# A change to a kernel

A Trainium2 kernel in raw Bass. Each change is traced through the code before it is run; then its result is given, and at the end why.

## The reference

~~~python
import jax, jax.numpy as jnp
from jax import lax
import numpy as np
D_MODEL = 1024
BATCH = 1
SEQ = 2048
DEPTH = 1
GRID_W = 64
HEAD_DIM = 64
N_Q_HEADS = 8
N_KV_HEADS = 2
Q_PER_KV = N_Q_HEADS // N_KV_HEADS
ATTN_WIDTH = N_Q_HEADS * HEAD_DIM
KV_WIDTH = N_KV_HEADS * HEAD_DIM
N_FOURIER_GROUPS = 4
FOURIER_GROUP_DIM = 128
FOURIER_WIDTH = N_FOURIER_GROUPS * FOURIER_GROUP_DIM
IN_WIDTH = ATTN_WIDTH + 2 * KV_WIDTH + FOURIER_WIDTH + 2 * D_MODEL
ROPE_THETA = 10000.0
ROPE_PAIRS_PER_AXIS = HEAD_DIM // 4
Q_BLOCK = 128
D_FF = 2816
CONV_WIDTH = 3
NORM_EPS = 1e-6
kernel_name = "hybrid_gqa_fnet_convffn_block"
def rms_norm(x, g):
    xf = x.astype(jnp.float32)
    y = xf * lax.rsqrt(jnp.mean(xf * xf, axis=-1, keepdims=True) + NORM_EPS)
    return (y * g.astype(jnp.float32)).astype(x.dtype)
def axial_rope_tables(seq_len):
    rows_count = seq_len // GRID_W
    row = jnp.repeat(jnp.arange(rows_count, dtype=jnp.float32), GRID_W)
    col = jnp.tile(jnp.arange(GRID_W, dtype=jnp.float32), rows_count)
    inv = ROPE_THETA ** (-jnp.arange(ROPE_PAIRS_PER_AXIS, dtype=jnp.float32) / ROPE_PAIRS_PER_AXIS)
    ang = jnp.concatenate([row[:, None] * inv, col[:, None] * inv], axis=-1)
    return jnp.cos(ang), jnp.sin(ang)
def apply_rope(x, cos, sin):
    xf = x.astype(jnp.float32).reshape(*x.shape[:-1], HEAD_DIM // 2, 2)
    x0, x1 = xf[..., 0], xf[..., 1]
    c = cos[None, :, None, :]
    s = sin[None, :, None, :]
    out = jnp.stack([x0 * c - x1 * s, x0 * s + x1 * c], axis=-1).reshape(x.shape)
    return out.astype(x.dtype)
def block_attention(q, k, v):
    B, S = q.shape[0], q.shape[1]
    nb = S // Q_BLOCK
    qb = q.reshape(B, nb, Q_BLOCK, N_KV_HEADS, Q_PER_KV, HEAD_DIM).transpose(1, 0, 2, 3, 4, 5)
    scale = HEAD_DIM ** -0.5
    def one_block(qi):
        s = jnp.einsum('bqkgd,bskd->bkgqs', qi, k, preferred_element_type=jnp.float32) * scale
        p = jax.nn.softmax(s, axis=-1).astype(v.dtype)
        return jnp.einsum('bkgqs,bskd->bqkgd', p, v)
    o = lax.map(one_block, qb)
    return o.transpose(1, 0, 2, 3, 4, 5).reshape(B, S, ATTN_WIDTH)
def fourier_mix(f):
    B, S = f.shape[0], f.shape[1]
    ff = f.astype(jnp.float32).reshape(B, S, N_FOURIER_GROUPS, FOURIER_GROUP_DIM)
    y = jnp.fft.fft2(ff, axes=(1, 3), norm="ortho").real
    return y.reshape(B, S, FOURIER_WIDTH).astype(f.dtype)
def depthwise_conv_centred(u, w, b):
    S = u.shape[1]
    half = CONV_WIDTH // 2
    up = jnp.pad(u, ((0, 0), (half, CONV_WIDTH - 1 - half), (0, 0)))
    y = up[:, 0:S] * w[0]
    for i in range(1, CONV_WIDTH):
        y = y + up[:, i:i + S] * w[i]
    return y + b
def setup_inputs(seed: int = 0) -> dict:
    key = jax.random.key(seed)
    ks = jax.random.split(key, 19)
    L = DEPTH
    def nrm(k, shape, scale):
        return jax.random.normal(k, shape, jnp.float32) * scale
    return {
        "x": nrm(ks[0], (BATCH, SEQ, D_MODEL), 1.0),
        "c": nrm(ks[1], (BATCH, D_MODEL), 1.0),
        "w_ada": nrm(ks[2], (L, D_MODEL, 6 * D_MODEL), 0.5 * D_MODEL ** -0.5),
        "b_ada": nrm(ks[3], (L, 6 * D_MODEL), 0.01),
        "mix_pre_g": 1.0 + nrm(ks[4], (L, D_MODEL), 0.02),
        "w_in": nrm(ks[5], (L, D_MODEL, IN_WIDTH), D_MODEL ** -0.5),
        "q_norm_g": 1.0 + nrm(ks[6], (L, HEAD_DIM), 0.02),
        "k_norm_g": 1.0 + nrm(ks[7], (L, HEAD_DIM), 0.02),
        "b_gate": nrm(ks[8], (L, 2 * D_MODEL), 0.01),
        "w_attn_branch": nrm(ks[9], (L, ATTN_WIDTH, D_MODEL), ATTN_WIDTH ** -0.5),
        "w_fourier_branch": nrm(ks[10], (L, FOURIER_WIDTH, D_MODEL), FOURIER_WIDTH ** -0.5),
        "w_out": nrm(ks[11], (L, D_MODEL, D_MODEL), D_MODEL ** -0.5),
        "mix_post_g": 1.0 + nrm(ks[12], (L, D_MODEL), 0.02),
        "ffn_pre_g": 1.0 + nrm(ks[13], (L, D_MODEL), 0.02),
        "w_up": nrm(ks[14], (L, D_MODEL, 2 * D_FF), D_MODEL ** -0.5),
        "conv_w": nrm(ks[15], (L, CONV_WIDTH, 2 * D_FF), CONV_WIDTH ** -0.5),
        "conv_b": nrm(ks[16], (L, 2 * D_FF), 0.01),
        "w_down": nrm(ks[17], (L, D_FF, D_MODEL), D_FF ** -0.5),
        "ffn_post_g": 1.0 + nrm(ks[18], (L, D_MODEL), 0.02),
    }
def reference(x, c, w_ada, b_ada, mix_pre_g, w_in, q_norm_g, k_norm_g, b_gate,
              w_attn_branch, w_fourier_branch, w_out, mix_post_g, ffn_pre_g,
              w_up, conv_w, conv_b, w_down, ffn_post_g):
    B, S = x.shape[0], x.shape[1]
    cos, sin = axial_rope_tables(S)
    c_act = jax.nn.silu(c)
    o1 = ATTN_WIDTH
    o2 = o1 + KV_WIDTH
    o3 = o2 + KV_WIDTH
    o4 = o3 + FOURIER_WIDTH
    o5 = o4 + D_MODEL
    for l in range(DEPTH):
        mod = (c_act @ w_ada[l] + b_ada[l])[:, None, :]
        shift1, scale1, gate1, shift2, scale2, gate2 = jnp.split(mod, 6, axis=-1)
        h = rms_norm(x, mix_pre_g[l]) * (1.0 + scale1) + shift1
        z = h @ w_in[l]
        q = z[..., :o1].reshape(B, S, N_Q_HEADS, HEAD_DIM)
        k = z[..., o1:o2].reshape(B, S, N_KV_HEADS, HEAD_DIM)
        v = z[..., o2:o3].reshape(B, S, N_KV_HEADS, HEAD_DIM)
        f = z[..., o3:o4]
        g_a = jax.nn.sigmoid(z[..., o4:o5] + b_gate[l, :D_MODEL])
        g_f = jax.nn.sigmoid(z[..., o5:] + b_gate[l, D_MODEL:])
        q = apply_rope(rms_norm(q, q_norm_g[l]), cos, sin)
        k = apply_rope(rms_norm(k, k_norm_g[l]), cos, sin)
        y_attn = block_attention(q, k, v) @ w_attn_branch[l]
        y_four = fourier_mix(f) @ w_fourier_branch[l]
        y = (g_a * y_attn + g_f * y_four) @ w_out[l]
        x = x + gate1 * rms_norm(y, mix_post_g[l])
        h = rms_norm(x, ffn_pre_g[l]) * (1.0 + scale2) + shift2
        u = depthwise_conv_centred(h @ w_up[l], conv_w[l], conv_b[l])
        a, bval = jnp.split(u, 2, axis=-1)
        y = (jax.nn.gelu(a, approximate=True) * bval) @ w_down[l]
        x = x + gate2 * rms_norm(y, ffn_post_g[l])
    return x
_drawn_inputs = setup_inputs
def setup_inputs(seed=0):
    import zlib
    import numpy as np
    out = dict(_drawn_inputs(seed))
    spreads = {}
    factors = {'b_ada': 3.787,
     'mix_pre_g': 8.0,
     'q_norm_g': 8.0,
     'k_norm_g': 8.0,
     'b_gate': 38.752,
     'mix_post_g': 8.0,
     'ffn_pre_g': 19.392,
     'conv_b': 40.302,
     'ffn_post_g': 33.136}
    for name, (base, spread) in spreads.items():
        noise = np.random.default_rng([zlib.crc32(name.encode()), seed]).standard_normal(out[name].shape)
        drawn = base * np.exp(spread * noise) if base else spread * noise
        out[name] = __import__('jax').numpy.asarray(drawn.astype(out[name].dtype))
    for name, factor in factors.items():
        out[name] = (out[name] * factor).astype(out[name].dtype)
    return out
~~~

## The kernel

This version passes the check below. Parts that the changes do not touch are left out, as marked.

~~~python
import math
from contextlib import ExitStack
import numpy as np
import concourse.bass as bass
from concourse import mybir
F32 = mybir.dt.float32
F32R = mybir.dt.float32r
ALU = mybir.AluOpType
ACT = mybir.ActivationFunctionType
AX = mybir.AxisListType
P = 128
D = 1024
# ... lines 13 to 16 left out
NB = S // BLK
HD = 64
NH = 8
NQC = NH * HD // P
NKV = 2
# ... lines 22 to 24 left out
NP = DFF // P
# ... lines 26 to 48 left out
    def sem(self, name):
        handle = self.ctx.enter_context(self.nc.semaphore(f"{self.tag}_{name}"))
        self.sem_nums.append(handle.num)
        return handle
# ... lines 53 to 72 left out
class Ada:
    KINDS = ("shift", "scale", "gate")
    def __init__(self, r, slots, parts, c_act, w_ada, b_cols, b_ada, pre_g, post_g, ones, mod, gate_rows):
# ... lines 76 to 81 left out
        self.gains = r.sb("ada_gains", [P, 2, KD])
# ... lines 83 to 91 left out
    def load_small(self, sp):
        sp.dma_start(self.bias[:], self.b_cols).then_inc(self.s_small, 16)
        sp.dma_start(self.gains[:], self.pre_g).then_inc(self.s_small, 16)
    def load(self, sp, i, first=0, last=KD):
        for k in range(first, last):
            n = KD * i + k
            if n >= self.slots:
                sp.wait_ge(self.s_acc, n - self.slots + 1)
            at = self.parts[i] * D
            sp.dma_start(self.w[:, n % self.slots, :], self.w_ada[k][:, at:at + D]).then_inc(self.s_w[n % self.slots], 16)
    def load_row(self, sp, i):
        part = self.parts[i]
        before = self.gates.index(part)
# ... lines 105 to 112 left out
    def accumulate(self, dve, i):
        for k in range(KD):
# ... lines 115 to 117 left out
            if k == 0:
                if i >= 2:
                    dve.wait_ge(self.s_sum, i - 1)
                dve.tensor_scalar(acc, w, c, None, ALU.mult).then_inc(self.s_acc, 1)
            else:
                dve.wait_ge(self.s_acc, n)
                dve.scalar_tensor_tensor(acc, w, c, acc, ALU.mult, ALU.add).then_inc(self.s_acc, 1)
# ... lines 125 to 138 left out
    def finish(self, dve, i):
# ... lines 140 to 142 left out
        if kind == "gate":
# ... lines 144 to 146 left out
            dve.tensor_tensor(self.row[:], self.brow[:], self.row[:], ALU.mult).then_inc(self.s_fin, 1)
            return
        dve.wait_ge(self.s_small, 32)
        dst = self.mod[:, 2 * j + 1, :] if kind == "shift" else self.col[:]
        dve.tensor_tensor(dst, self.ps_col[:, KD * i:KD * (i + 1)], self.bias[:, part * KD:(part + 1) * KD], ALU.add)\
            .then_inc(self.s_fin, 1)
        if kind == "scale":
            dve.wait_ge(self.s_fin, 2 * i + 1)
            dve.scalar_tensor_tensor(self.mod[:, 2 * j, :], self.col[:], 1.0, self.gains[:, j, :], ALU.add, ALU.mult)\
# ... lines 156 to 158 left out
def norm_phase(nc, tag, x_d, nblocks, ident, scale, shift, hT_hi, hT_lo, make_ada=None, c_d=None, c_act=None):
    TB = BLK // P
    RING = 4
    ON_DVE = (1, 4, 7)
    with Res(nc, tag) as r:
        x = [r.sb(f"x{i}", [P, TB, D]) for i in range(2)]
        junk = r.sb("junk", [P, D], mybir.dt.bfloat16)
        sums, mean, std, rstd = ([r.sb(f"{n}{i}", [P, TB]) for i in range(2)] for n in ("sums", "mean", "std", "rstd"))
# ... lines 167 to 169 left out
        names = ("squares", "mean", "root", "rstd", "scaled", "turned", "full", "hi", "lo_dve", "lo_pool")
        s_sq, s_mean, s_std, s_rstd, s_xn, s_tr, s_full, s_hi, s_lo_dve, s_lo_pool = (r.sem(n) for n in names)
        if make_ada:
            s_c, s_silu = r.sem("c_loaded"), r.sem("silu")
# ... lines 174 to 180 left out
        def low_part(engine, n, done):
            b, k = divmod(n, KD)
            cols = slice(b * BLK, (b + 1) * BLK)
            engine.wait_ge(s_hi, n + 1)
            engine.tensor_tensor(hT_lo[:, k, cols], full[:, n % RING, :], hT_hi[:, k, cols], ALU.subtract).then_inc(done, 1)
        with r.block() as block:
            @block.sync
            def _(sp):
# ... lines 189 to 193 left out
                if make_ada:
                    sp.dma_start(c_raw[:], c_d).then_inc(s_c, 16)
                    ada.load(sp, 0, 0, 4)
                    load_x(0)
                    ada.load(sp, 0, 4)
                    ada.load_small(sp)
                    ada.load(sp, 1)
# ... lines 201 to 205 left out
            def _(act):
                def root(b):
# ... lines 208 to 214 left out
                    act.activation(std[u][:], mean[u][:], ACT.Sqrt).then_inc(s_std, 1)
                if make_ada:
                    act.wait_ge(s_c, 16)
                    act.activation(c_act[:], c_raw[:], ACT.Silu).then_inc(s_silu, 1)
                root(0)
                for b in range(nblocks):
                    if b + 1 < nblocks:
                        root(b + 1)
# ... lines 223 to 232 left out
            def _(dve):
                def scale_rows(b):
                    u = b % 2
                    dve.wait_ge(s_sq, (b + 1) * TB)
                    dve.tensor_scalar(mean[u][:], sums[u][:], 1.0 / D, EPS, ALU.mult, ALU.add).then_inc(s_mean, 1)
                    dve.wait_ge(s_std, b + 1)
                    dve.reciprocal(rstd[u][:], std[u][:]).then_inc(s_rstd, 1)
                    dve.wait_ge(s_rstd, b + 1)
                    for j in range(TB):
                        dve.tensor_scalar(x[u][:, j, :], x[u][:, j, :], rstd[u][:, j:j + 1], None, ALU.mult).then_inc(s_xn, 1)
# ... lines 243 to 280 left out
def f_phase(nc, w_f, hT_hi, hT_lo, f_d, make_ada):
    with Res(nc, "fin") as r:
# ... lines 283 to 289 left out
        s_hi, s_lo, s_mm, s_ev = (r.sem(n) for n in ("hi", "lo", "mm", "ev"))
# ... lines 291 to 293 left out
        with r.block() as block:
            @block.sync
            def _(sp):
                for k in range(KD):
                    if k >= WS:
                        sp.wait_ge(s_lo, k - WS + 1)
                    sp.dma_start(w_st[:, k % WS, :], w_f[k]).then_inc(s_w[k % WS], 16)
                ada.load_small(sp)
                for i in range(4):
                    ada.load(sp, i)
# ... lines 304 to 310 left out
            def _(dve):
                for k in range(KD):
# ... lines 313 to 315 left out
                    dve.tensor_tensor(w_lo[:, k, :], w_st[:, k % WS, :], w_hi[:, k, :], ALU.subtract).then_inc(s_lo, 1)
# ... lines 317 to 324 left out
                        act.wait_ge(s_out[t % 4], 16 * (t // 4))
                    act.activation(out[:, t % 4, :], ps[:, t % 4, :], ACT.Copy).then_inc(s_ev, 1)
                    act.wait_ge(s_ev, t + 1)
                    act.dma_start(f_d[t], out[:, t % 4, :]).then_inc(s_out[t % 4], 16)
            @block.tensor
            def _(pe):
                for t in range(NT):
                    if t in ADA_AT:
                        ada.over_partitions(pe, ADA_AT.index(t))
                    if t >= 4:
                        pe.wait_ge(s_ev, t - 3)
                    for k in range(KD):
                        if t == 0:
                            pe.wait_ge(s_lo, k + 1)
                        cols = slice(t * P, (t + 1) * P)
                        m = product3(pe, ps[:, t % 4, :], hT_hi[:, k, cols], hT_lo[:, k, cols],
                                     w_hi[:, k, :], w_lo[:, k, :], k == 0, k == KD - 1)
                    m.then_inc(s_mm, 1)
def proj_phase(nc, w_z, hT_hi, hT_lo, b_gate, qk_g, rope_cos, rope_sin, swap_d, head_mean_d, ident, f_d, qk_d, gates_d,
               z_d, v_d, m_d):
    NQKV = NQC + 2
    NROPE = NB * (NQC + 1)
    C1, C2, C3 = (math.cos(2 * math.pi * n / N1) for n in (1, 2, 3))
    NV = 53
    PER = 2 * KD // NG
    NC = NQKV + 2 * KD
    NU = NT * NB
    with Res(nc, "proj") as r:
        w_st = r.sb("w_st", [P, 2, KD, P])
        w_hi = [r.sb(f"w_hi{i}", [P, KD, P], F32R) for i in range(2)]
        w_lo = [r.sb(f"w_lo{i}", [P, KD, P], F32R) for i in range(2)]
        out = r.sb("out", [P, NB, BLK])
        side_at = (nc.sbuf_base + 31) // 32 * 32
        side = r.sb("side", [P, 4, S])
        cos, sin = side[:, 0, :], side[:, 1, :]
# ... lines 360 to 366 stand in the diff
        mrow = r.sb("mrow", [P, P], F32R)
        q_hi = [nc.alloc_sbuf_tensor_at(f"proj_q_hi{i}", [P, S], F32R, offset=side_at + (2 + i) * S * 4) for i in range(2)]
        zg, sq, std, rot = (side[:, a, b * 2 * BLK:(b + 1) * 2 * BLK].rearrange("p (s q) -> p s q", s=2)
                            for a in (2, 3) for b in (0, 1))
        z, eo = (side[:, a, :].rearrange("p (n c) -> p n c", n=N1) for a in range(2))
        k_hi = hi_st[:].rearrange("p n c -> p (n c)")
        ps = r.ps("ps", [P, NB, BLK])
        ps_ms = r.ps("ps_ms", [P, 2, BLK])
        ps_sw = r.ps("ps_sw", [P, 2, BLK])
        ps_m = [ps_ms, ps_sw]
        s_c, s_eps = r.sem("consts"), r.sem("eps_written")
# ... lines 378 to 383 stand in the diff
        s_q = [r.sem(f"q_hi_loaded{i}") for i in range(2)]
        s_un, s_mr, s_m2, s_mt, s_mc, s_mst = (
            r.sem(n) for n in ("max_scores", "max_read", "max_of_row", "max_turned", "max_row", "max_stored"))
        s_gst = [r.sem(f"gate_stored{n}") for n in range(NB)]
        s_st = [r.pool_dma_sem(f"rotated_stored{n}") for n in range(NB)]
        STORED = 32 * (NQC + 1)
        units = [[] for _ in range(NB * 2 * KD)]
        FIRST_OF, GROUPS_OF = [NB, 0, 0, 0], [NB * PER - NB, NB * PER, NB * PER, NB * PER - 3]
        for m in range(NG * NU):
            g, i = divmod(m, NU)
            units[NB * PER * g + FIRST_OF[g] + i * GROUPS_OF[g] // NU].append(m)
        with r.block() as block:
            @block.sync
            def _(sp):
                def load(c, u):
# ... lines 399 to 412 stand in the diff
                    sp.dma_start(q_hi[g % 2][:].bitcast(F32), qk_d[0, g]).then_inc(s_q[g % 2], 16)
                def store_gate(j, n):
                    sp.wait_ge(s_out, NB * (j + 1) + n + 1)
                    sp.dma_start(gates_d[n, j], out[:, n, :]).then_inc(s_gst[n], 16)
                def store_v(n):
                    sp.wait_ge(s_v, 4 * (n + 1))
                    for a in range(NKV):
                        sp.dma_start(v_d[a][:, n * BLK:(n + 1) * BLK], v_hl[:, a].bitcast(F32)).then_inc(s_vst, 16)
                sp.wait_ge(s_rot, NROPE)
                load_f(0)
                for n in range(NB):
                    sp.wait_ge(s_st[n], 64)
                load_q(0)
                load_q(1)
                for j in range(2 * KD):
                    g, in_quarter = divmod(j, PER)
                    if NQKV + j + 2 < NC:
                        sp.wait_ge(s_lo, NQKV + j + 1)
                        load(NQKV + j + 2, j % 2)
                    if in_quarter == 0 and g:
                        sp.wait_ge(s_zst, 32 * g)
                        load_f(g)
                        if g + 1 < NG:
                            sp.wait_ge(s_un, NU * g)
                            load_q(g + 1)
                    for n in range(NB):
                        store_gate(j, n)
                        if j == 0:
                            store_v(n)
                    if in_quarter == PER - 1:
                        sp.wait_ge(s_z, 2 * (g + 1))
                        sp.dma_start(z_d[0, g], side[:, 1, :]).then_inc(s_zst, 16)
                        sp.dma_start(z_d[1, g], side[:, 0, :]).then_inc(s_zst, 16)
                sp.wait_ge(s_mc, 1)
                sp.dma_start(m_d.rearrange("h (t q) -> (h t) q", q=P), mrow[:].bitcast(F32)).then_inc(s_mst, 16)
# ... lines 448 to 453 left out
            def _(pool):
                for c in range(NQC + 1):
                    for n in range(NB):
                        cols = slice(n * BLK, (n + 1) * BLK)
                        pool.wait_ge(s_rhi, NB * c + n + 1)
                        pool.dma_start(qk_d[0, c, :, cols], hi_st[:, n, :].bitcast(F32)).then_inc(s_st[n], 16)
                        pool.wait_ge(s_rlo, NB * c + n + 1)
                        pool.dma_start(qk_d[1, c, :, cols], out[:, n, :]).then_inc(s_st[n], 16)
# ... lines 462 to 471 left out
                def scaled(o, c, a):
                    step(pool.tensor_scalar(o, a, c, None, ALU.mult))
# ... lines 474 to 521 left out
                    scaled(w, C1, q3)
                    scaled(t, C3, q1)
                    add(w, w, t)
                    sub(im(7), u, w)
                    add(w, u, w)
                    scaled(im(1), -1.0, w)
                    scaled(w, C3, q3)
                    scaled(t, C1, q1)
                    sub(w, t, w)
                    sub(im(5), v, w)
                    add(w, v, w)
                    scaled(im(3), -1.0, w)
                for group in range(NG):
                    n = 0
                    pool.wait_ge(s_f, 16 * (group + 1))
                    dft_even()
                    dft_odd_re()
                    dft_odd_im()
                    assert n == NV, n
                    pool.tensor_copy(eo.bitcast(F32R), z).then_inc(s_z, 1)
                    pool.wait_ge(s_z, 2 * group + 1)
                    pool.tensor_tensor(z.bitcast(F32R), z, eo.bitcast(F32R), ALU.subtract).then_inc(s_z, 1)
                for n in range(NB):
                    pool.wait_ge(s_st[n], STORED)
            @block.scalar
            def _(act):
                def hi_part(c, i, u):
                    act.wait_ge(s_w[u], 16 * i + 16)
                    act.activation(w_hi[u][:], w_st[:, u, :, :], ACT.Copy).then_inc(s_hi, 1)
                def root(c, n):
                    act.wait_ge(s_ms, 4 * c + n + 1)
                    if c or n >= 2:
                        act.wait_ge(s_rot, 4 * c + n - 1)
                    act.activation(std[:, n % 2, :], ps_ms[:, n % 2, :], ACT.Sqrt, bias=eps[:, 0:1]).then_inc(s_std, 1)
                def rotated_hi(i):
# ... lines 557 to 563 stand in the diff
                        act.wait_ge(s_mm, 4 * c)
                    hi_part(c + 1, (c + 1) // 2, (c + 1) % 2)
                    for n in range(NB):
                        act.wait_ge(s_mm, 4 * c + n + 1)
                        if c or n >= 2:
                            act.wait_ge(s_rot, 4 * c + n - 1)
                        act.activation(zg[:, n % 2, :], ps[:, n, :], ACT.Copy, scale=gains[:, c:c + 1])
                        act.activation(sq[:, n % 2, :], ps[:, n, :], ACT.Square).then_inc(s_zg, 1)
                        if c or n >= 2:
                            rotated_hi(4 * c + n - 2)
                        if n:
                            root(c, n - 1)
                    root(c, NB - 1)
                def next_hi(c):
                    act.wait_ge(s_mm, 4 * c)
                    hi_part(c + 1, (c + 1) // 2, (c + 1) % 2)
                next_hi(NQC + 1)
                rotated_hi(NROPE - 2)
                for n in range(NB):
                    if n == 1:
                        rotated_hi(NROPE - 1)
                    act.wait_ge(s_mm, 4 * (NQC + 1) + n + 1)
                    act.wait_ge(s_st[n], STORED)
                    act.activation(out[:, n, :], ps[:, n, :], ACT.Copy).then_inc(s_out, 1)
                for j in range(2 * KD):
                    if NQKV + j + 1 < NC:
                        next_hi(NQKV + j)
                    for n in range(NB):
                        act.wait_ge(s_mm, 4 * (NQKV + j) + n + 1)
                        if j == 0:
                            act.wait_ge(s_tr, n + 1)
                        else:
                            act.wait_ge(s_gst[n], 16 * j)
                        act.activation(out[:, n, :], ps[:, n, :], ACT.Sigmoid, bias=bg[:, j:j + 1]).then_inc(s_out, 1)
            @block.vector
            def _(dve):
                def lo_part(c, u):
                    dve.wait_ge(s_hi, c + 1)
                    dve.tensor_tensor(w_lo[u][:], w_st[:, u, :, :], w_hi[u][:], ALU.subtract).then_inc(s_lo, 1)
                def rotated_lo(i):
                    dve.wait_ge(s_rhi, i + 1)
                    dve.tensor_tensor(out[:, i % NB, :].bitcast(F32R), out[:, i % NB, :], hi_st[:, i % NB, :],
# ... lines 606 to 628 stand in the diff
                lo_part(NQKV, 0)
                rotated_lo(NROPE - 1)
                def split_v(n):
                    src = ps_sw[:, n % 2, :].rearrange("p (t a d) -> p a t d", a=NKV, d=HD)
                    dve.wait_ge(s_tr, n + 1)
                    if n:
                        dve.wait_ge(s_vst, 16 * NKV * n)
                    at = [v_hl[:, a].rearrange("p (t c) -> p t c", c=P) for a in range(NKV)]
                    for a in range(NKV):
                        dve.tensor_copy(at[a][:, :, 0:HD], src[:, a]).then_inc(s_v, 1)
                    dve.wait_ge(s_v, 4 * n + 2)
                    for a in range(NKV):
                        dve.tensor_tensor(at[a][:, :, HD:P], src[:, a], at[a][:, :, 0:HD], ALU.subtract).then_inc(s_v, 1)
                mx_of = mx.rearrange("p (a t q) -> p a t q", a=2, q=NB)
                def read_max(m):
                    g, i = divmod(m, NU)
                    tile, quarter = divmod(i, NB)
                    dve.wait_ge(s_un, m + 1)
                    if g and i == 0:
                        dve.wait_ge(s_m2, g)
                    dve.tensor_reduce(mx_of[:, :, tile, quarter], ps_m[m % 2][:], AX.X, ALU.max).then_inc(s_mr, 1)
                    if i == NU - 1:
                        dve.wait_ge(s_mr, m + 1)
                        dve.tensor_reduce(mx2[:, 2 * NT * g:2 * NT * (g + 1)], mx.rearrange("p (t q) -> p t q", q=NB), AX.X,
                                          ALU.max).then_inc(s_m2, 1)
                for j in range(2 * KD):
                    for n in range(NB):
                        if n == 1 and NQKV + j + 1 < NC:
                            lo_part(NQKV + j + 1, (j + 1) % 2)
                        for m in units[NB * j + n]:
                            read_max(m)
                        if j == 0:
                            split_v(n)
                dve.wait_ge(s_mt, 1)
                dve.tensor_scalar(mrow[:], ps_ms[:, 0, 0:P], -1.0, None, ALU.mult).then_inc(s_mc, 1)
            @block.tensor
            def _(pe):
                def block_products(n, u, between=()):
                    for k in range(KD):
                        m = product3(pe, ps[:, n, :], w_hi[u][:, k, :], w_lo[u][:, k, :],
                                     hT_hi[:, k, n * BLK:(n + 1) * BLK], hT_lo[:, k, n * BLK:(n + 1) * BLK],
                                     k == 0, k == KD - 1)
                        if k == KD - 1:
                            m.then_inc(s_mm, 1)
                        for i, unit in enumerate(between):
                            if (i // 2 + 1) * KD // ((len(between) + 1) // 2) == k + 1:
# ... lines 675 to 685 stand in the diff
                    for n in range(NB):
                        if c:
                            pe.wait_ge(s_zg, 4 * (c - 1) + n + 1)
                        if c <= NQC and n >= 2:
                            rope_products(c, n - 2)
                        if c and n < 2:
                            rope_products(c - 1, n + 2)
                        block_products(n, c % 2)
                def turn_v(n):
                    pe.wait_ge(s_out, n + 1)
                    if n < 2:
                        pe.wait_ge(s_rot, NROPE)
                    else:
                        pe.wait_ge(s_v, 4 * (n - 1))
                    for t in range(BLK // P):
                        m = pe.transpose(ps_sw[:, n % 2, t * P:(t + 1) * P], out[:, n, t * P:(t + 1) * P], ident[:])
                    m.then_inc(s_tr, 1)
                def max_scores(m):
                    g, i = divmod(m, NU)
                    tile, quarter = divmod(i, NB)
                    if i == 0:
                        pe.wait_ge(s_q[g % 2], 16 * (g // 2 + 1))
                    if m == 0:
                        pe.wait_ge(s_rot, NROPE)
                        pe.wait_ge(s_rhi, NROPE)
                    if m == 1:
                        pe.wait_ge(s_v, 4 * NB)
                    if m >= 2:
                        pe.wait_ge(s_mr, m - 1)
                    for a in range(2):
                        rows = slice(a * HD, (a + 1) * HD)
                        q = pe.matmul(ps_m[m % 2][:, a, :], q_hi[g % 2][rows, tile * P:(tile + 1) * P],
                                      k_hi[rows, quarter * BLK:(quarter + 1) * BLK], start=True, stop=True)
                    q.then_inc(s_un, 1)
                for j in range(2 * KD):
                    pe.wait_ge(s_lo, NQKV + j + 1)
# ... lines 722 to 727 left out
                pe.transpose(ps_ms[:, 0, 0:P], mx2, ident[:]).then_inc(s_mt, 1)
        return s_st
def fourier_phase(nc, heads, z_d, t_pos, t_chan, yT_d, used_sems):
    with Res(nc, "fft") as r:
# ... lines 732 to 747 left out
        NY = len(PIECES)
# ... lines 749 to 754 left out
        with r.block() as block:
            @block.sync
            def _(sp):
                def load_z(g):
                    if g >= 2:
                        sp.wait_ge(s_g, NBK * (g - 1))
                    for a in range(2):
                        for part, dst in enumerate((z_hi, z_lo)):
                            halves = lambda z: z.rearrange("p (b a n) -> p a b n", a=2, b=2)[:, a]
                            sp.dma_start(halves(dst[:, g % 2, :, :].rearrange("p n c -> p (n c)").bitcast(F32)),
# ... lines 765 to 786 left out
            def _(act):
# ... lines 788 to 795 left out
                def copy_y(g, j):
# ... lines 797 to 801 left out
                    src = ps_y[:, (NY * g + j) % 4, 0:m * P].rearrange("p (k m) -> p k m", k=m)
                    dst = at[:, kk:kk + m, :]
                    if mirrored:
                        dst = at[:, N1 - kk - m + 1:N1 - kk + 1, :][:, ::-1, ::-1]
                    act.activation(dst, src, ACT.Copy).then_inc(s_yev, 1)
# ... lines 807 to 817 left out
            def _(dve):
                def split_table(n, hi, lo, src):
                    dve.tensor_copy(hi, src).then_inc(s_tabs, 1)
                    dve.wait_ge(s_tabs, 2 * n + 1)
                    dve.tensor_tensor(lo, src, hi, ALU.subtract).then_inc(s_tabs, 1)
# ... lines 823 to 877 left out
class Heads:
# ... lines 879 to 885 left out
    def load_kv(self, sp, a):
        rows = slice(a * HD, (a + 1) * HD)
        kv = self.kv[a][:].bitcast(F32)
        for dst, src in ((kv[0:HD, 0, :], self.qk_d[0, NQC, rows, :]), (kv[HD:P, 0, :], self.qk_d[1, NQC, rows, :]),
                         (kv[:, 1, :], self.v_d[a]), (kv[0:HD, 2, :], self.qk_d[0, NQC, rows, :])):
            sp.dma_start(dst, src).then_inc(self.s_kv[a], 16)
    def load_q(self, sp, h):
        u, c, rows = h % 2, h // 2, slice(h % 2 * HD, (h % 2 + 1) * HD)
        q1, q2 = (q[u][:].bitcast(F32) for q in (self.q1, self.q2))
        for dst, src in ((q1[0:HD, :], self.qk_d[0, c, rows, :]), (q1[HD:P, :], self.qk_d[0, c, rows, :]),
                         (q2[0:HD, :], self.qk_d[1, c, rows, :]), (q2[HD:HD + 1, :], self.m_d[h:h + 1, :])):
            sp.dma_start(dst, src).then_inc(self.s_q[u], 16)
# ... lines 898 to 908 left out
def attention_phase(nc, heads, ones, o_d, sums_d):
# ... lines 910 to 917 left out
    with Res(nc, "att") as r:
# ... lines 919 to 930 left out
        s_s, s_exp, s_hi, s_lo, s_pv = (r.sem(n) for n in ("scores", "exp", "p_hi", "p_lo", "pv"))
# ... lines 932 to 938 left out
        with r.block() as block:
            @block.sync
            def _(sp):
                def store(b):
                    h, qb = divmod(b, NB)
                    cols = slice(qb * BLK, (qb + 1) * BLK)
                    sp.wait_ge(s_oc, b + 1)
                    for half in range(2):
                        sp.dma_start(o_d[half, h, :, cols], o_sb[half * HD:(half + 1) * HD, b % 2, :]).then_inc(s_st[b % 2], 16)
                    sp.wait_ge(s_rc, b + 1)
                    sp.dma_start(sums_d[h:h + 1, cols], row[:, b % 2, :]).then_inc(s_rst[b % 2], 16)
# ... lines 950 to 962 left out
            def _(act):
                def exp(s):
                    act.wait_ge(s_s, s + 1)
                    if s >= RING:
                        act.wait_ge(s_lo, s - RING + 1)
# ... lines 968 to 992 left out
            def _(dve):
                def lo(s):
                    dve.wait_ge(s_hi, s + 1)
                    dve.tensor_tensor(prob_lo[:, s % LAG, :], prob[:, s % RING, :], prob_hi[:, s % LAG, :], ALU.subtract)\
                        .then_inc(s_lo, 1)
# ... lines 998 to 1018 left out
            def _(pe):
                def scores(s):
                    b, kp = divmod(s, KP)
                    h, qb = divmod(b, NB)
                    cols = slice(qb * BLK, (qb + 1) * BLK)
# ... lines 1024 to 1031 left out
                    for j in range(2):
                        keys = slice((2 * kp + j) * P, (2 * kp + j + 1) * P)
                        at = ps_s[:, s % 3, j * BLK:(j + 1) * BLK]
                        pe.matmul(at, kv[h % 2][:, 0, keys], q1[h % 2][:, cols], start=True, stop=False)
                        m = pe.matmul(at, kv[h % 2][:, 2, keys], q2[h % 2][:, cols], start=False, stop=True)
                    m.then_inc(s_s, 1)
                def pv(s):
                    b, kp = divmod(s, KP)
                    pe.wait_ge(s_lo, s + 1)
# ... lines 1041 to 1044 left out
                    for j in range(2):
                        t = 2 * kp + j
                        v = kv[b // NB % 2][:, 1, t * P:(t + 1) * P]
                        for part, src in enumerate((prob_hi, prob_lo)):
                            m = pe.matmul(ps_o[:], v, src[:, s % LAG, j * BLK:(j + 1) * BLK],
                                          start=t == 0 and part == 0, stop=t == NT - 1 and part == 1)
                    m.then_inc(s_pv, 1)
                def row_sum(s):
# ... lines 1053 to 1060 left out
                    for j in range(2):
                        for part, src in enumerate((prob_hi, prob_lo)):
                            m = pe.matmul(ps_r[:], ones_r[:], src[:, s % LAG, j * BLK:(j + 1) * BLK], start=False,
# ... lines 1064 to 1085 left out
class Second:
    SLOTS = NT // 2 + 1
    def __init__(self, nc, r, w_up, h_d, ident, scale, shift):
# ... lines 1089 to 1110 left out
        (self.s_sq, self.s_mean, self.s_std, self.s_rstd, self.s_xn, self.s_tr, self.s_full, self.s_hi,
         self.s_lo) = (r.sem(n) for n in names)
# ... lines 1113 to 1116 left out
class Norm2:
    TB = BLK // P
    def __init__(self, sec, x1, stats, staged, junk, banks):
        self.sec, self.x1, self.staged, self.junk, self.banks = sec, x1, staged, junk, banks
        self.sums, self.mean, self.std, self.rstd = (stats[:, i * self.TB:(i + 1) * self.TB] for i in range(4))
# ... lines 1122 to 1126 left out
    def root(self, act, b):
        act.wait_ge(self.sec.s_mean, b + 1)
        act.activation(self.std, self.mean, ACT.Sqrt).then_inc(self.sec.s_std, 1)
    def scale_rows(self, dve, b, wait_stored=None):
        s = self.sec
        dve.wait_ge(s.s_sq, self.TB * (b + 1))
        dve.tensor_scalar(self.mean, self.sums, 1.0 / D, EPS, ALU.mult, ALU.add).then_inc(s.s_mean, 1)
        dve.wait_ge(s.s_std, b + 1)
        dve.reciprocal(self.rstd, self.std).then_inc(s.s_rstd, 1)
        dve.wait_ge(s.s_rstd, b + 1)
        for j in range(self.TB):
            if wait_stored:
                wait_stored(j)
            dve.tensor_scalar(self.x1[:, j, :], self.x1[:, j, :], self.rstd[:, j:j + 1], None, ALU.mult).then_inc(s.s_xn, 1)
# ... lines 1141 to 1149 left out
    def full_and_hi(self, act, b, k):
# ... lines 1151 to 1155 left out
        for dst, done in ((full, s.s_full), (hi.bitcast(F32R), s.s_hi)):
            act.activation(dst, self.banks[:, k % 4, :], ACT.Identity, bias=s.shift[:, k:k + 1], scale=s.scale[:, k:k + 1])\
                .then_inc(done, 1)
    def low(self, dve, b, k):
# ... lines 1160 to 1162 left out
        dve.tensor_tensor(full.bitcast(F32R), full, hi.bitcast(F32R), ALU.subtract).then_inc(s.s_lo, 1)
    def store(self, act, b, k):
        s, n = self.sec, KD * b + k
        cols = slice(b * BLK, (b + 1) * BLK)
        act.wait_ge(s.s_lo, n + 1)
        for part in range(2):
            act.dma_start(s.h_d[part, k, :, cols], self.staged[:, 2 * (n % 2) + 1 - part, :]).then_inc(s.s_hst[n % 2], 16)
def mixing(nc, r, sec, x_d, w_branch, w_out_d, o_d, sums_d, rec_d, yT_d, gates_d, gate_rows, x1_d):
    TB = BLK // P
    KB = NQC
# ... lines 1173 to 1193 left out
    sums, mean, std, rstd = (stats[:, 2 * i:2 * i + 2] for i in range(4))
# ... lines 1195 to 1206 left out
    s_whi, s_wlo, s_act, s_br, s_mg = (
        r.sem(n) for n in ("w_hi_made", "w_lo_made", "act_steps", "branch", "merge_steps"))
    s_sq, s_mean, s_std, s_rstd, s_n1 = (r.sem(n) for n in ("squares", "mean", "root", "rstd", "scaled"))
    def sync(sp):
# ... lines 1211 to 1218 left out
        def load_o(b, second=st_b):
            if b:
                sp.wait_ge(s_act, AS * b)
            for half, dst in ((0, st_a), (1, second)):
                for t in range(2):
                    src = o_d[half].rearrange("(c t) d s -> t d c s", t=2)[t][:, :, b * BLK:(b + 1) * BLK]
                    sp.dma_start(dst[t * HD:(t + 1) * HD, :, :], src).then_inc(s_o, 16)
        def load_rec(b, dst):
            for t in range(2):
                src = rec_d.rearrange("(c t) s -> t c s", t=2)[t:t + 1, :, b * BLK:(b + 1) * BLK]
                sp.dma_start(dst[t * HD:(t + 1) * HD, :, :], src.broadcast_to([HD, KB, BLK])).then_inc(s_rb, 16)
# ... lines 1230 to 1234 left out
        def body(b):
# ... lines 1236 to 1250 left out
            for j in range(TB):
# ... lines 1252 to 1266 left out
                if j == 1 and last:
                    sp.wait_ge(s_wlo, KD * NB)
                    for u in range(2):
                        wu.load(sp, 0, u)
# ... lines 1271 to 1293 left out
    def scalar(act):
# ... lines 1295 to 1300 left out
        def body(b):
            for m in range(KD):
# ... lines 1303 to 1308 left out
                if m == 0:
                    act.wait_ge(s_x1, TB * b)
                    norm2.squares(act, b - 1, TB - 1)
                    norm2.root(act, b - 1)
# ... lines 1313 to 1321 left out
            for j in range(TB):
# ... lines 1323 to 1332 left out
                act.activation(std[:, j % 2:j % 2 + 1], mean[:, j % 2:j % 2 + 1], ACT.Sqrt).then_inc(s_std, 1)
# ... lines 1334 to 1339 left out
    def vector(dve):
# ... lines 1341 to 1344 left out
        def split_first_acts():
# ... lines 1346 to 1353 left out
            dve.tensor_tensor(st_a[:], st_a[:], x_staged, ALU.mult).then_inc(s_act, 1)
# ... lines 1355 to 1358 left out
        def split_acts(b, part):
            n = AS * b
            if part == 1:
                dve.wait_ge(s_act, n + 1)
                dve.wait_ge(s_rb, 32 * (b + 1))
                dve.tensor_tensor(st_a[:], st_a[:], st_b[:], ALU.mult).then_inc(s_act, 1)
# ... lines 1365 to 1378 left out
        def merge(b, m):
# ... lines 1380 to 1386 left out
            dve.tensor_tensor(ga, ps_b[:, m % 2, 0, :], ga, ALU.mult).then_inc(s_mg, 1)
            dve.tensor_tensor(gf, ps_b[:, m % 2, 1, :], gf, ALU.mult).then_inc(s_mg, 1)
# ... lines 1389 to 1394 left out
        def body(b):
# ... lines 1396 to 1408 left out
            for j in range(TB):
# ... lines 1410 to 1418 left out
                dve.tensor_scalar(mean[:, u:u + 1], sums[:, u:u + 1], 1.0 / D, EPS, ALU.mult, ALU.add)\
                    .then_inc(s_mean, 1)
                dve.wait_ge(s_std, n + 1)
                dve.reciprocal(rstd[:, u:u + 1], std[:, u:u + 1]).then_inc(s_rstd, 1)
# ... lines 1423 to 1425 left out
                dve.scalar_tensor_tensor(x1[:, j, :], ps_y[:, u, :], rstd[:, u:u + 1], g1[:], ALU.mult, ALU.mult)\
# ... lines 1427 to 1431 left out
        dve.reciprocal(total[:], total[:]).then_inc(s_rec, 1)
# ... lines 1433 to 1437 left out
    def tensor(pe):
        for b in range(NB):
# ... lines 1440 to 1455 left out
            for j in range(TB):
# ... lines 1457 to 1462 left out
                for k in range(KD):
# ... lines 1464 to 1467 left out
                    for half in range(2):
                        cols = slice(half * BLK, (half + 1) * BLK)
                        q = product3(pe, ps_y[:, j % 2, cols], mg_hi[:, k, rows], mg_lo[:, k, rows],
                                     wo_hi[:, k, cols], wo_lo[:, k, cols], k == 0, k == KD - 1)
                q.then_inc(s_y, 1)
    return sync, gpsimd, scalar, vector, tensor
class UpWeights:
# ... lines 1475 to 1478 left out
        self.after = place.at
        self.s_w = [r.sem(f"wu_loaded{i}") for i in range(2)]
        self.s_whi, self.s_wlo = r.sem("wu_hi_made"), r.sem("wu_lo_made")
    def load(self, sp, i, j):
        if i:
            sp.wait_ge(self.s_wlo, 2 * i + j - 1)
        sp.dma_start(self.st[:, j, :], self.w_up[2 * (i % NP) + j]).then_inc(self.s_w[j], 16)
# ... lines 1486 to 1493 left out
def feeding(nc, r, sec, w_dn, conv, gate_rows, gk_d, x1_d, out_d):
# ... lines 1495 to 1536 left out
        r.sem(n) for n in ("up", "u_copied", "conv_steps", "conv", "gelu", "g", "g_hi_made", "g_lo_made"))
    s_gst, s_gk = ([r.sem(f"{n}{v}") for v in range(2)] for n in ("g_stored", "g_loaded"))
    s_dn, s_y, s_sq, s_std, s_rstd, s_n, s_o = (
        r.sem(n) for n in ("down", "y_added", "squares", "root", "rstd", "scaled", "out"))
    def sync(sp):
# ... lines 1542 to 1569 left out
        for i in range(NI):
# ... lines 1571 to 1577 left out
            if i + 1 < NI:
                for j in range(2):
                    wu.load(sp, i + 1, j)
# ... lines 1581 to 1603 left out
    def scalar(act):
# ... lines 1605 to 1638 left out
        def finish(half):
            done = downs(NP * (half + 1) - 1)
            for t in range(TILES[half]):
                k = FIRST_TILE[half] + t
                act.wait_ge(s_y, done + 2 * t + 2)
# ... lines 1644 to 1647 left out
                act.activation(std[:, k:k + 1], sums[:, k:k + 1], ACT.Sqrt, bias=eps[:, 0:1], scale=1.0 / D)\
                    .then_inc(s_std, 1)
# ... lines 1650 to 1652 left out
        norm2.root(act, LB)
# ... lines 1654 to 1657 left out
    def vector(dve):
        def convolve(i, j):
# ... lines 1660 to 1672 left out
            dve.tensor_scalar(cv[:, j, :], u[:, j, 0:NCV], one(0), one(3), ALU.mult, ALU.add).then_inc(s_cs, 1)
            dve.wait_ge(s_cs, n + 2)
            dve.scalar_tensor_tensor(cv[:, j, :], u[:, j, 1:NCV + 1], one(1), cv[:, j, :], ALU.mult, ALU.add)\
                .then_inc(s_cs, 1)
            dve.wait_ge(s_cs, n + 3)
            dve.scalar_tensor_tensor(cv[:, j, :], u[:, j, 2:NCV + 2], one(2), cv[:, j, :], ALU.mult, ALU.add)\
# ... lines 1679 to 1697 left out
        def norm_tile(half, t):
            k = FIRST_TILE[half] + t
            at = y[:, slot(half, t), :]
            dve.wait_ge(s_std, k + 1)
            dve.reciprocal(rstd[:, k:k + 1], std[:, k:k + 1]).then_inc(s_rstd, 1)
            dve.wait_ge(s_rstd, k + 1)
            dve.scalar_tensor_tensor(at, at, rstd[:, k:k + 1], g2[:], ALU.mult, ALU.mult).then_inc(s_n, 1)
        def body(i):
# ... lines 1706 to 1720 left out
            dve.tensor_tensor(cv[:, 0, :], cv[:, 0, :], cv[:, 1, :], ALU.mult).then_inc(s_g, 1)
# ... lines 1722 to 1746 left out
    def tensor(pe):
        def group(i, j, n, k):
            cols = slice(n * BLK, (n + 1) * BLK)
            return product3(pe, ps_u[:, j, n, :], wu.w_hi[:, j, k, :], wu.w_lo[:, j, k, :],
                            h_hi[:, k, cols], h_lo[:, k, cols], k == 0, k == KD - 1)
# ... lines 1752 to 1775 left out
        def down(i):
# ... lines 1777 to 1783 left out
            for t in range(TILES[half]):
                g = slice(OFF[half] + t * P, OFF[half] + (t + 1) * P)
                for n in range(2):
# ... lines 1787 to 1789 left out
                    cols = slice(n * BLK, (n + 1) * BLK)
                    product3(pe, ps_d[:, q % 4, :], g_hi[:, v, g], g_lo[:, v, g],
                             wd_hi[:, v, cols], wd_lo[:, v, cols], True, True).then_inc(s_dn, 1)
# ... lines 1793 to 1829 left out
def program(nc, x, c, w_ada, b_cols, b_ada, pre_g, post_g, w_f, w_z, b_gate, qk_g, w_branch, w_out, w_up, conv, w_dn,
            t_pos, t_chan, rope_cos, rope_sin, swap, head_mean, ident_d, out, scratch_kind="Internal"):
# ... lines 1832 to 1835 left out
    qk_d = scratch("qk", [2, NQC + 1, P, S])
# ... lines 1837 to 1847 left out
    with Res(nc, "keep") as keep:
# ... lines 1849 to 1855 left out
        with Res(nc, "h1") as h1:
# ... lines 1857 to 1860 left out
            kept = proj_phase(nc, w_z, h_hi, h_lo, b_gate, qk_g, rope_cos, rope_sin, swap, head_mean, ident, f_d,
# ... lines 1862 to 1872 left out
def tables():
    n2, k2 = np.arange(P)[:, None], np.arange(P)[None, :]
    pos = np.empty((K1, P, 3, P))
    for k1 in range(K1):
        a = 2 * np.pi * ((n2 * (k1 + N1 * k2)) % S) / S
        pos[k1, :, 0], pos[k1, :, 1], pos[k1, :, 2] = np.sin(a), np.cos(a), -np.sin(a)
    a = 2 * np.pi * ((n2 * k2) % P) / P
    chan = np.stack([np.cos(a), np.sin(a), -np.sin(a)], 1) / math.sqrt(S * P)
# ... lines 1881 to 1886 left out
    swap = np.zeros((P, P))
    swap[np.arange(P) ^ 1, np.arange(P)] = 1.0
    head_mean = np.kron(np.eye(2), np.full((HD, HD), 1.0 / HD))
    made = {"t_pos": pos.transpose(1, 0, 2, 3).reshape(P, K1, 3 * P), "t_chan": chan.reshape(P, 3 * P), "rope_cos": np.cos(ang),
            "rope_sin": sign * np.sin(ang), "swap": swap, "head_mean": head_mean, "ident_d": np.eye(P)}
    return {k: np.ascontiguousarray(v.astype(np.float32)) for k, v in made.items()}
def layouts(a):
# ... lines 1894 to 1904 left out
    bga, bgf = by_channel(a["b_gate"][0, :D]), by_channel(a["b_gate"][0, D:])
    by_pairs = np.concatenate([np.arange(HD) + HD * (c + NH // 2 * half) for c in range(NQC) for half in range(2)])
    w_qkv = np.concatenate([w_in[:, :, by_pairs], w_in[:, :, NH * HD:o3]], 2)
    wa = chunks(a["w_attn_branch"][0][by_pairs].reshape(NQC, P, D))
# ... lines 1909 to 1913 left out
    laid = {
# ... lines 1915 to 1923 left out
        "b_gate": np.stack([bga, bgf], 2).reshape(P, 2 * KD),
        "qk_g": np.stack([q_g] * NQC + [k_g], 1),
# ... lines 1926 to 1943 left out
~~~

## The check

Each version is built for the chip and then run in the instruction-level simulator with its race detector on. The run must end, and the outputs must be finite and agree with the reference within bounds. A version can fail by a data race, a semaphore race, a deadlock, NaN or inf, wrong values, a read of memory that it has not written, or a refusal by the build. The simulator fills memory that was never written with NaN and refuses most reads of bytes that still belong to an earlier tile. The race detector takes semaphore waits and drains, with what follows from them, as order. Queue order serves between TensorE's matmuls and transposes, except in the row-tile case below; on another engine it does not order a compute instruction's write after an earlier compute instruction's read, whatever the distance. It also counts as data races, when nothing orders them, two engines on one PSUM bank and 32-partition quadrant, reads included; two matmuls from different row tiles of one tiling mode into one bank and quadrant; and two Pool instructions in which different Q7 cores both read or both write the same 16 partitions, the cores being counted from each operand's start partition. A wait on an engine's compute instruction covers its earlier compute instructions. Most reads of SBUF or PSUM bytes last written under another tensor's name are refused, padding included.

## Change 1, to the kernel above

~~~diff
--- before.py
+++ after.py
@@ -360,7 +360,7 @@
         bg = r.sb("bg", [P, 2 * KD])
         gains = r.sb("gains", [P, NQC + 1])
         small = r.sb("small", [P, 4, P])
-        swap, head_mean, mx, mx2 = (small[:, i, :] for i in range(4))
+        head_mean, mx, mx2 = (small[:, i, :] for i in range(1, 4))
         eps = r.sb("eps", [P, 1])
         hi_st = r.sb("hi_st", [P, NB, BLK], F32R)
         v_hl = r.sb("v_hl", [P, NKV, BLK], F32R)
@@ -378,6 +378,7 @@
         s_w = [r.sem(f"w_loaded{i}") for i in range(2)]
         s_hi, s_lo, s_mm, s_zg, s_ms, s_std, s_rot, s_out, s_rope = (
             r.sem(n) for n in ("w_hi_made", "w_lo_made", "products", "zg_sq", "mean_swap", "root", "rotated", "v_or_gate", "rope"))
+        s_sw = [r.sem(f"pairs_swapped{i}") for i in range(2)]
         s_rhi, s_rlo = r.sem("rotated_hi"), r.sem("rotated_lo")
         s_f, s_dft, s_z, s_zst = (r.sem(n) for n in ("f_loaded", "dft_steps", "z_split", "z_stored"))
         s_tr, s_v, s_vst = r.sem("v_turned"), r.sem("v_split"), r.sem("v_stored")
@@ -399,14 +400,20 @@
                     sp.dma_start(w_st[:, u:u + 1, :, :],
                                  w_z[bass.ds(c, 1), :, :].rearrange("o p (k m) -> p o k m", k=KD)).then_inc(s_w[u], 16)
                 load(0, 0)
-                for dst, src in ((cos, rope_cos), (sin, rope_sin), (bg[:], b_gate), (gains[:], qk_g), (swap, swap_d),
+                for dst, src in ((cos, rope_cos), (sin, rope_sin), (bg[:], b_gate), (gains[:], qk_g),
                                  (head_mean, head_mean_d)):
                     sp.dma_start(dst, src).then_inc(s_c, 16)
                 load(1, 1)
-                with sp.Fori(0, NQKV // 2) as i:
-                    for u in range(2):
-                        sp.wait_ge(s_lo, 2 * i + u + 1)
-                        load(2 * i + u + 2, u)
+                def swap_pairs(i):
+                    sp.wait_ge(s_zg, i + 1)
+                    for a in range(2):
+                        sp.dma_start(rot[a:P:2, i % 2, :], zg[1 - a:P:2, i % 2, :]).then_inc(s_sw[i % 2], 16)
+                for c in range(NQKV):
+                    sp.wait_ge(s_lo, c + 1)
+                    load(c + 2, c % 2)
+                    if c <= NQC:
+                        for n in range(NB):
+                            swap_pairs(NB * c + n)
                 def load_f(g):
                     sp.dma_start(z, f_d.rearrange("t p c -> p t c")[:, :, g * P:(g + 1) * P]).then_inc(s_f, 16)
                 def load_q(g):
@@ -557,7 +564,7 @@
                     act.wait_ge(s_rot, i + 1)
                     act.activation(hi_st[:, i % NB, :], out[:, i % NB, :], ACT.Copy).then_inc(s_rhi, 1)
                 hi_part(0, 0, 0)
-                act.wait_ge(s_c, 16 * 6)
+                act.wait_ge(s_c, 16 * 5)
                 act.wait_ge(s_eps, 1)
                 for c in range(NQC + 1):
                     if c:
@@ -606,23 +613,23 @@
                                       ALU.subtract).then_inc(s_rlo, 1)
                 dve.memset(eps[:], EPS).then_inc(s_eps, 1)
                 lo_part(0, 0)
-                dve.wait_ge(s_c, 16 * 6)
+                dve.wait_ge(s_c, 16 * 5)
                 for c in range(NQC + 1):
                     lo_part(c + 1, (c + 1) % 2)
                     for n in range(NB):
                         cols = slice(n * BLK, (n + 1) * BLK)
-                        done = 4 * (4 * c + n)
+                        i = 4 * c + n
+                        done = 3 * i
                         zc, rc, sc = zg[:, n % 2, :], rot[:, n % 2, :], std[:, n % 2, :]
-                        dve.wait_ge(s_ms, 4 * c + n + 1)
-                        dve.tensor_tensor(rc, ps_sw[:, n % 2, :], sin[:, cols], ALU.mult).then_inc(s_rope, 1)
+                        dve.wait_ge(s_sw[n % 2], 32 * (i // 2 + 1))
+                        dve.tensor_tensor(rc, rc, sin[:, cols], ALU.mult).then_inc(s_rope, 1)
                         dve.tensor_tensor(zc, zc, cos[:, cols], ALU.mult).then_inc(s_rope, 1)
                         dve.wait_ge(s_rope, done + 2)
                         dve.tensor_tensor(rc, rc, zc, ALU.add).then_inc(s_rope, 1)
-                        dve.wait_ge(s_std, 4 * c + n + 1)
-                        dve.reciprocal(sc, sc).then_inc(s_rope, 1)
                         if c or n:
                             rotated_lo(4 * c + n - 1)
-                        dve.wait_ge(s_rope, done + 4)
+                        dve.wait_ge(s_std, 4 * c + n + 1)
+                        dve.wait_ge(s_rope, done + 3)
                         if c:
                             dve.wait_ge(s_st[n], 32 * c)
                         dve.tensor_tensor(out[:, n, :], rc, sc, ALU.mult).then_inc(s_rot, 1)
@@ -675,11 +682,10 @@
                                 max_scores(unit)
                 def rope_products(c, n):
                     if c == 0 and n == 0:
-                        pe.wait_ge(s_c, 16 * 6)
+                        pe.wait_ge(s_c, 16 * 5)
                     pe.wait_ge(s_zg, 4 * c + n + 1)
                     if c or n >= 2:
                         pe.wait_ge(s_rot, 4 * c + n - 1)
-                    pe.matmul(ps_sw[:, n % 2, :], swap, zg[:, n % 2, :], start=True, stop=True)
                     pe.matmul(ps_ms[:, n % 2, :], head_mean, sq[:, n % 2, :], start=True, stop=True).then_inc(s_ms, 1)
                 for c in range(NQC + 2):
                     pe.wait_ge(s_lo, c + 1)
~~~

### Trace

1. Hunks in order.
 - Hunk 1: `small` slices; `swap` (index 0) is dropped, while `head_mean`, `mx`, `mx2` come from indices 1 to 3.
 - Hunk 2: two new semaphores `s_sw`.
 - Hunk 3: on sync, one constant load fewer, the `Fori` becomes a Python loop, and `swap_pairs` DMAs from `zg` into `rot`.
 - Hunks 4 and 5: ScalarE and VectorE wait for `16 * 5`. VectorE waits on `s_sw`, multiplies `rc` in place and counts three `s_rope` steps; `dve.reciprocal(sc, sc)` is gone, and the `s_std` wait moves.
 - Hunk 6: TensorE waits for `16 * 5`, and the matmul into `ps_sw` is gone.

2. Slices and constants. `range(1, 4)` gives `head_mean` = 1, `mx` = 2, `mx2` = 3, as before. The loads on `s_c` are cos, sin, bg, gains and head_mean: five, 80 in total. All three waits ask for 80. No printed line reads `small[:, 0, :]` any more. Closed.

3. Weight loads. NQKV = 4 + 2 = 6. The old loop ran i = 0..2 with u = 0, 1: loads 2..7 after `s_lo` 1..6. The new one at c = 0 waits for `s_lo` >= 1 and loads 2 into slot 0; at c = 5 it waits for 6 and loads 7 into slot 1. The sequence is the same. `load(0, 0)` already passes a plain integer to `bass.ds`, so the form is in use.

4. Does the swap DMA compute the right permutation? The table has `swap[p ^ 1, p] = 1`, so the matmul gave out[p] = zg[p ^ 1]. With a = 0, partitions 0, 2, .. 126 of `rot` take 1, 3, .. 127 of `zg`; a = 1 does the reverse. Each side is [64, 512] fp32. Only dim 0 steps partitions, by two. The Trainium skill's DMA page faults later dims that step partitions, and takes the partition from dim 0; this access keeps to dim 0. SBUF on both sides, no cast, issued from sync: legal.

5. Is `zg` complete before the DMA reads it? The Copy into `zg` precedes the Square with `.then_inc(s_zg, 1)` on ScalarE, and a wait on that covers the earlier instruction. `swap_pairs(i)` waits for i + 1. For i = 0 it is 1, for i = 9 it is 10, for the last, i = 19, it is 20 = NROPE. Closed.

6. Can the DMA overwrite `rot` while it is read? The last reader of slot i % 2 is the multiply of i - 2, which raises `s_rot` to i - 1. ScalarE waits for `s_rot >= 4 * c + n - 1` = i - 1 before it writes `zg` for i, and only then increments `s_zg`. At i = 2 this is `s_rot` >= 1. Ordered.

7. Can `zg` be overwritten while the DMA reads it? VectorE's `zc` multiply follows the wait for `s_sw[i % 2]` at `32 * (i // 2 + 1)`: i = 0: 32, i = 9: 160 on sem 1, i = 19: 320 on sem 1. Two DMAs give 32 per use. ScalarE's next write of the slot, at i + 2, waits for `s_rot` i + 1, which follows. The DMA page warns that two DMAs in flight on one semaphore can meet an intermediate value; here the wait takes the full sum of both, and the pair for i + 2 cannot start before that wait has passed. No semaphore race.

8. `s_rope`: three increments per i, so before i it is 3i; waits at 3i + 2 and 3i + 3. At i = 19: 59 and 60. No count is unreachable, and the add is complete before `rc` is read.

9. The removed `s_ms` wait on VectorE covered `ps_sw`, no longer read here. `sq` and `ps_ms` still close: `root` waits for `s_ms`, the final multiply waits for `s_std`, and reuse at i + 2 waits for `s_rot` i + 1. `std` is rewritten by `root` for i + 2 after the same. `ps_sw` is first written in `turn_v` or `max_scores`, each with its own waits; `turn_v(0)` writes before VectorE reads.

10. Deadlock? At c, sync holds in swaps of c until `s_zg` 4c + 4. Those need `s_mm` of c and `hi_part(c + 1)`, thus load c + 1, which sync issued at iteration c - 1, or before the loop for c = 0. VectorE's `lo_part(c + 1)` comes before its rope steps of c and needs the same load. TensorE at c + 1 needs `s_lo` c + 2, already reachable. At c = 5 sync waits for `s_lo` 6, produced at the start of VectorE's c = 4. ScalarE's `s_rot` i - 1 needs swap i - 2, whose `s_zg` was given two steps earlier. No cycle.

11. Overlays: `q_hi` lies on `side` rows 2 and 3, which hold `zg`, `sq`, `std`, `rot`. Sync issues `load_q` after `s_rot` NROPE, which implies all swaps landed. Closed.

12. Arithmetic of the last multiply. `root` is outside the diff: `ACT.Sqrt` with bias eps, so `std` = sqrt(mean(z^2) + eps). Before, `reciprocal` turned it into 1/std. Now `dve.tensor_tensor(out[:, n, :], rc, sc, ALU.mult)` multiplies by std itself. Does another line invert it? `ACT.Sqrt` in `root` is unchanged and the printed vector block has no reciprocal left. So q and k are multiplied by their rms instead of divided. This is certain on every schedule.

13. Does it remain finite? `mix_pre_g` is scaled by 8, and scale1 adds a spread of about 0.3, so h has rms about 8.4; w_in has scale D^-0.5, so z has rms about 8.4. q and k each grow by rms^2, about 70; scores grow by about 4900. With gains of 8, correct scores after the 1/8 have spread about 64 and row maxima near 200; now these are near 1e6.

14. The subtracted maximum is approximate. `max_scores` uses only `q_hi` and `k_hi`, and `mrow` is `F32R`, a rounded format, as the hi/lo splits in the kernel imply. At 200 an error near 2^-12 is about 0.05 and harmless. At 1e6 it is of the order of 100, in either sign, while fp32 exp overflows past about 88 and vanishes below about -103. The scores themselves use hi and lo parts, so the mismatch reaches `exp`.

15. Over 8 heads x 2048 queries, some rows should have a top argument above 88: `prob` is inf, and `prob - prob_hi` is inf - inf = NaN. In rows with the opposite sign the whole sum can be 0 and `dve.reciprocal(total[:], total[:])` gives inf, times 0 is NaN. The exact width of F32R and the exp call's arguments are in left out lines or not given, so this is likely rather than proven; if every row stayed in range the values would be finite and wrong.

16. Weighing. Ordering, counts, layout and the swap DMA all close. The missing reciprocal is certain. Its first visible effect should be overflow or zero sums in the softmax, met before any comparison; plain wrong values are the second choice. The forecast is NaN or inf.

Verdict before the run: it produces NaN or inf (chance of passing: 2 in 100).

### Result

The version produced NaN or inf.

~~~text
NonfiniteError: dt.float32@att_ps_s_set:[[3072, 128], [1, 1024]]_acted has 17 nonfinite elements, 0.012969970703125%
~~~

## Trying a fix

Step 12 found it: `dve.reciprocal(sc, sc)` is gone, so `std` multiplies instead of dividing. The message's 17 nonfinite elements, 0.01297 percent of 128 by 1024, lie in an activation of `ps_s` in attention, matching steps 13 to 15.

~~~diff
--- before.py
+++ after.py
@@ -620,5 +620,5 @@
                         cols = slice(n * BLK, (n + 1) * BLK)
                         i = 4 * c + n
-                        done = 3 * i
+                        done = 4 * i
                         zc, rc, sc = zg[:, n % 2, :], rot[:, n % 2, :], std[:, n % 2, :]
                         dve.wait_ge(s_sw[n % 2], 32 * (i // 2 + 1))
@@ -630,5 +630,6 @@
                             rotated_lo(4 * c + n - 1)
                         dve.wait_ge(s_std, 4 * c + n + 1)
-                        dve.wait_ge(s_rope, done + 3)
+                        dve.reciprocal(sc, sc).then_inc(s_rope, 1)
+                        dve.wait_ge(s_rope, done + 4)
                         if c:
                             dve.wait_ge(s_st[n], 32 * c)
~~~

`sc` again holds 1/std before the last multiply, and its wait for `done + 4` covers both the add and the reciprocal. Four increments per step give 78 and 80 at i = 19. `root` rewrites the slot only after `s_rot`, so no new race appears. The remaining risk is a second fault in the swap DMAs that the overflow hid; their counts and order close, so passing is likely. Chance of passing: 93 in 100.

The patched version passed the check.

The run confirms that the division was the fault: with the reciprocal back, outputs agree with the reference, though the patched version was not run on a chip. The patch cures it and keeps the swap by DMA; VectorE only regains its fourth step, counted in `s_rope`. No other printed line needs mending. The run does not show by which path the lost division made the activation of the scores nonfinite, nor test the two hunks apart.

## Why change 1 failed

The deciding rule comes from the reference: `rms_norm` multiplies by `lax.rsqrt` of the mean square plus eps, so what `ACT.Sqrt` gives has to be inverted once before it multiplies. Before the change `dve.reciprocal(sc, sc)` did that, and the wait at `done + 4` held the last multiply behind it. A chip would compute the same wrong product, so it is harmed too; whether it also overflows there is not run.

The trace in hindsight. The forecast was right. Step 12 decided it and holds; step 13's scale holds as well. The doubt of step 15, whether the scores leave exp's range, is settled as far as the activated tile, but the message does not tell inf from NaN. That the mismatch between maximum and score is what does it remains likely only: F32R's width and the exp call's arguments were left out, so steps 14 and 15 were estimates. The result does not confirm the later path through `prob - prob_hi` or zero sums. The swap DMA and its semaphores, closed in steps 4 to 7, stand unchanged in the patched version, which passes.

To carry over. When a change to a normalization chain drops or moves a step, follow the scale operand from the root to the final multiply and check that something still inverts it. Then estimate the factor this puts on softmax scores, since a maximum taken from high parts alone may no longer keep exp in range.
